# A change to a kernel

A Trainium2 kernel in raw Bass. Each change is traced through the code before it is run; then its result is given, and at the end why.

## The inputs

From the reference program:

~~~python
D_MODEL = 1024
BATCH = 1
SEQ = 256
DEPTH = 2
QBLK = 128
NORM_EPS = 1e-6
ROPE_BASE = 10000.0
MAX_POS_OFFSET = 4096
A_HEADS = 8
A_HEAD_DIM = 64
IDX_HEADS = 4
IDX_DIM = 64
DSA_TOPK = 256
A_WIDTH = A_HEADS * A_HEAD_DIM
B_HEADS = 4
B_QK_DIM = 64
B_V_DIM = 128
RET_CHUNK = 128
B_WIDTH = B_HEADS * B_V_DIM
C_HEADS = 4
C_QK_DIM = 64
C_V_DIM = 128
C_WIDTH = C_HEADS * C_V_DIM
D_HEADS = 8
D_NOPE_DIM = 64
D_ROPE_DIM = 32
D_V_DIM = 64
D_Q_LORA = 256
D_KV_LORA = 128
D_WIDTH = D_HEADS * D_V_DIM
EVEN_MIX_WIDTH = A_WIDTH + B_WIDTH
ODD_MIX_WIDTH = C_WIDTH + D_WIDTH
EVEN_WIDTHS = (A_WIDTH, A_WIDTH, A_WIDTH, A_WIDTH,
               IDX_HEADS * IDX_DIM, IDX_DIM, IDX_HEADS,
               B_HEADS * B_QK_DIM, B_HEADS * B_QK_DIM,
               B_WIDTH, B_WIDTH)
ODD_WIDTHS = (C_HEADS * 2 * C_QK_DIM, C_HEADS * 2 * C_QK_DIM,
              C_WIDTH, C_WIDTH,
              D_Q_LORA, D_KV_LORA, D_ROPE_DIM, D_WIDTH)
EVEN_IN = sum(EVEN_WIDTHS)
N_MEM = 256
def setup_inputs(seed=0):
    out = dict(first_inputs(seed))
    for name, value in second_inputs(seed + 1).items():
        if name != "x":
            out[name + "_2"] = value
    return out
def setup_inputs(seed=0):
    import zlib
    import numpy as np
    out = dict(_drawn_inputs(seed))
    spreads = {}
    factors = {'diff_subln': 4.51,
     'mla_q_norm': 8.0,
     'mla_kv_norm': 8.0,
     'a_cmp_pe_k_2': 8.0,
     'a_cmp_pe_v_2': 8.0,
     'b_w_mem_kv_2': 2.913,
     'ffn_conv_b_2': 8.0}
    for name, (base, spread) in spreads.items():
        noise = np.random.default_rng([zlib.crc32(name.encode()), seed]).standard_normal(out[name].shape)
        drawn = base * np.exp(spread * noise) if base else spread * noise
        out[name] = jnp.asarray(drawn.astype(out[name].dtype))
    for name, factor in factors.items():
        out[name] = (out[name] * factor).astype(out[name].dtype)
    return out
~~~

## The kernel

This version passes the check below. Parts that the changes do not touch are left out, as marked.

~~~python
import math
from contextlib import ExitStack
import numpy as np
import concourse.bass as bass
from concourse import mybir
F = mybir.dt.float32
R = mybir.dt.float32r
I32 = mybir.dt.int32
ALU = mybir.AluOpType
ACT = mybir.ActivationFunctionType
AX = mybir.AxisListType.X
P = 128
T = 256
# ... lines 14 to 27 left out
def stream_plan():
# ... lines 29 to 74 left out
    tiles("o_k", o, span(512, 512))
# ... lines 76 to 157 left out
class Tally:
# ... lines 159 to 162 left out
    def mark(self, topic, key, by):
        n = self.count.get(topic, 0) + by
# ... lines 165 to 173 left out
class Engine:
# ... lines 175 to 180 left out
    def wait_ge(self, topic, *key):
        t = self.tally
        if t.sems is None:
            return
        v = t.at[topic, key] if key else t.count.get(topic, 0)
        if v > self.seen.get(topic, 0):
            self.i.wait_ge(t.sems[topic], v)
            self.seen[topic] = v
    def sig(self, topic, *key, by=1):
        self.tally.mark(topic, key, by)
        return (self.tally.sems[topic] if self.tally.sems else None), by
    def fill(self, bank, *emptied_by):
        for step in self.emptied.get(bank, ()):
            self.wait_ge(*step)
        self.emptied[bank] = emptied_by
class Group:
    def __init__(self, g, kind, q, sides, W, h0, n, at, z=0):
        self.g, self.kind, self.q, self.sides, self.W, self.h0, self.n, self.at, self.z = g, kind, q, sides, W, h0, n, at, z
        self.nb = W // P
        self.turned = sides[0:1] if kind == "diff" else sides
        self.m = self.l = self.banks = self.slots = self.pts = self.out = None
        self.turn_banks = None
        self.slots_before = self.pts_before = None
    def column(self, side, c):
        if self.kind == "diff":
            return len(self.sides[0]) * side + c
        if self.kind == "nsa":
            h, z = self.sides[side][c]
            return 2 * (h - self.h0) + z
        return self.sides[side][c] - self.h0
def build(nc, inp, out_dram):
    with ExitStack() as ctx:
        _build(nc, ctx, inp, out_dram, stream_plan()[0])
def _build(nc, ctx, inp, out_dram, plan):
    def sb(name, shape, dt=F):
        return ctx.enter_context(nc.sbuf_tensor(name, shape, dt))
    raw = sb("raw", [P, NRAW, UNIT])
    whi = sb("whi", [P, NSPLIT, UNIT], R)
    wlo = sb("wlo", [P, NSPLIT, UNIT], R)
    x = sb("x", [P, 2, DM])
    rows = sb("rows", [P, 2, DM])
    thi = sb("thi", [P, 8, T], R)
    tlo = sb("tlo", [P, 8, T], R)
    r2 = sb("r2", [P, 2048], R)
    vecs = sb("vecs", [P, 2, DM])
    sm = sb("sm", [P, 6, 512])
    pt = sb("pt", [P, 4, 512])
    kmT = sb("kmT", [P, 2, 2, T])
    vm = sb("vm", [P, 2, 2, T])
    tb = sb("tb", [P, 12 * T])
    stat = sb("stat", [P, 1024])
    ident = sb("ident", [P, P])
    scaled = sb("scaled", [P, P])
    tri = sb("tri", [P, T])
    relb = sb("relb", [32, 12])
    cols = sb("cols", [P, 4])
    cmpmask = sb("cmpmask", [P, 2, 15])
    conv = sb("conv", [P, 2, 22, 4])
    w2 = sb("w2", [P, 2, 192])
    peT = sb("peT", [P, 2, 16])
    lamb = sb("lamb", [P, 256])
    small = sb("small", [P, 512])
    bc = sb("bc", [P, 512])
    nhalf = sb("nhalf", [P, 8])
# ... lines 245 to 251 stand in the diff
    hotrev = sm[0:32, 5, 0:384]
    ipos, fpos = small[:, 0:256].bitcast(I32), small[:, 256:512]
    csr = small[:, 0:256]
    subln, qkvn = bc[:, 0:128], bc[:, 128:512]
    bl = arena[0:12, AW - 384:AW]
    lamp = lamb[:, :].rearrange("p (a b n) -> p a b n", a=2, b=2)
    half = [slice(0, 512), slice(512, 1024)]
    ghi = r2[:, 0:1024].rearrange("p (s n) -> p s n", s=2)
    glo = r2[:, 1024:2048].rearrange("p (s n) -> p s n", s=2)
    l2hi = r2[:, 0:768].rearrange("p (k n) -> p k n", k=3)
    l2lo = r2[:, 768:1536].rearrange("p (k n) -> p k n", k=3)
    r2hi = r2[:, 0:1024].rearrange("p (k n) -> p k n", k=4)
    r2lo = r2[:, 1024:2048].rearrange("p (k n) -> p k n", k=4)
    class Area:
        def __init__(self):
            self.at = 0
        def get(self, *shape):
            n = int(np.prod(shape))
            v = arena[:, self.at:self.at + n]
            self.at += n
            assert self.at <= AW, self.at
            if len(shape) == 2:
                v = v.rearrange("p (a b) -> p a b", a=shape[0])
            if len(shape) == 3:
                v = v.rearrange("p (a b c) -> p a b c", a=shape[0], b=shape[1])
            return v
    stats = {}
    def st(key, n):
        if key not in stats:
            at = sum(m for _, m in stats.values())
            assert at + n <= 1024
            stats[key] = (at, n)
        at = stats[key][0]
        return stat[:, at:at + n]
    A = Area()
    E = dict(qT=A.get(4, T), kT=A.get(4, T), iqT=A.get(2, T), ikT=A.get(T), iw=A.get(2, 4), av=A.get(2, 512),
             bv=A.get(2, 512), ag=A.get(2, 512), pre=A.get(4, T), post=A.get(4, T), sc=A.get(384),
             dmask=A.get(384), rtmp=A.get(2, T), mx8=A.get(2, 8))
    E["bg"] = E["pre"].rearrange("p k n -> p (k n)").rearrange("p (q n) -> p q n", q=2)
    A = Area()
    O = dict(qT=A.get(4, T), kT=A.get(4, T), vv=A.get(2, 512), dg=A.get(2, 512), qf=A.get(8, T),
             kr=A.get(T), dv=A.get(2, 512), ltmp=A.get(T), kf=A.get(8, T))
    O["cg"] = O["qf"][:, 0:4, :].rearrange("p k n -> p (k n)").rearrange("p (q n) -> p q n", q=2)
    O["lrows"] = O["kf"][:, 0:3, :].rearrange("p a n -> p (a n)").rearrange("p (a n) -> p a n", a=2)
    A = Area()
    N = dict(qT=A.get(6, T), qmT=A.get(2, T), kc2=A.get(T), vc2=A.get(T), kk=A.get(2, T), vsw=A.get(2, 128),
             gte=A.get(2, 36), blk=A.get(2, 16, 15), hid=A.get(2, 16), hrep=A.get(2, 128),
             vbd=A.get(4, 64), kcmp=A.get(32), pc=A.get(2, 384), pcT=A.get(2, 384), more=A.get(6, 512))
    N["hrow"], N["otmp"] = N["pcT"].rearrange("p q n -> p (q n)")[:, 0:512], arena[:, 2048:2560]
    A = Area()
    M = dict(qT=A.get(6, T), kT=A.get(6, T), vv=A.get(2, 768), qmT=A.get(2, T), more=A.get(6, 512))
    A = Area()
    FFN = dict(apad=A.get(2, 2 * 258), cvt=A.get(2, 512), gf=A.get(2, 512), up0=A.get(2, 512))
    U, unit_name = {}, []
    for u, p in enumerate(plan):
        U.setdefault(p["name"], []).append(u)
        unit_name.append(p["name"])
# ... lines 309 to 320 left out
    TILED = ("mk0", "mk1", "e_idx", "e_rot", "e_q", "e_k", "o_q", "o_kr", "o_k", "a_c", "a_qm", "a_q", "b_qm", "b_k", "b_q")
# ... lines 322 to 354 left out
    in_turn(*both("o_lora"), *both("o_v"), *each("o_q"), *each("o_kr"), *[("o_uq", i) for i in range(4)],
            *[("o_ukv", i) for i in range(4)], *each("o_k"), *both("o_dg"), *both("o_cg"))
# ... lines 357 to 360 left out
    def group(kind, q, sides, h0, n, at, W=None, z=0):
# ... lines 362 to 414 left out
    EVEN += woven(slots, (0, [[("rt", 0, 1)], [("rt", 0, 2)], [("rt", 1, 0)], [("rt", 1, 1)], [("rt", 1, 2)], [("rt", 2, 0)], [], [], [("brow",)]]), (2, [[("iw",)], [("score", 0)], [("score", 1)]]), (5, [[("top", k)] for k in range(8)] + [[("top_mask",)]]),
# ... lines 416 to 437 left out
    slots += tile_steps("o_k") + chunk_steps("o_dg") + chunk_steps("o_cg")
# ... lines 439 to 474 left out
    after = {2: [("log", m0)], 3: [("log", m1)], 4: turn_of(m0), 5: turn_of(m1) + done(m0) + [("log", g2)], 6: done(m1), 7: [("mix", "b", 0)] + turn_of(g2),
             8: done(g2), 9: [("log", g3)], 10: [("log", g4)], 11: turn_of(g3), 12: turn_of(g4) + done(g3), 13: done(g4), 14: [("mix", "b", 1)],
             15: [("log", g5)]}
# ... lines 478 to 483 left out
    def sp_loads(s, units):
        for u in units:
# ... lines 486 to 493 left out
            s.i.dma_start(raw[:, u % NRAW, 0:n], src).then_inc(*s.sig(f"raw{u % NRAW}", u, by=16))
# ... lines 495 to 506 left out
    def dve_split(d, upto):
        for u in due(d, upto - 1):
            j, n = split_no[u] % NSPLIT, plan[u]["len"]
            d.wait_ge("hi", u)
            d.i.tensor_tensor(wlo[:, j, 0:n], raw[:, u % NRAW, 0:n], whi[:, j, 0:n].bitcast(F), ALU.subtract).then_inc(*d.sig("lo", u))
# ... lines 512 to 581 left out
    def dve_rows_t(d, k, q):
        for i in range(2):
            b, c = 2 * q + i, slice(q * P, q * P + P)
            d.wait_ge("thi", k, b)
            d.i.tensor_tensor(tlo[:, 4 * i:4 * i + 4, c], ps[:, 4 + b, :].rearrange("p (k n) -> p k n", k=4),
                              thi[:, 4 * i:4 * i + 4, c].bitcast(F), ALU.subtract).then_inc(*d.sig("tlo", k, b))
# ... lines 588 to 600 left out
    def dve_mix(d, s, i):
        hi, lo, n = mixed(2 * i)
        d.wait_ge("mix_hi", s, i)
        d.i.tensor_tensor(lo[:, n:n + 2, :], ps[:, 6, :].rearrange("p (k n) -> p k n", k=2), hi[:, n:n + 2, :].bitcast(F), ALU.subtract
# ... lines 605 to 640 left out
    def mask_of(g, side, c):
# ... lines 642 to 644 left out
        if g.kind in ("nsa", "moba"):
            h = cell[0] if g.kind == "nsa" else cell
            return TB[:, h, 128:256] if g.q == 0 else TB[:, h, :]
# ... lines 648 to 661 left out
    def pe_log(p, g):
# ... lines 663 to 665 left out
            p.wait_ge("ev", "e_k", h1 // 2)
        elif g.kind == "mla":
            p.wait_ge("evd", "o_uq", h1 // 2)
            p.wait_ge("ev", "o_ukv", 1)
            p.wait_ge("ev", "krep")
        elif g.kind == "diff":
            p.wait_ge("ev", "o_q", h1)
            p.wait_ge("ev", "o_k", h1)
        elif g.kind == "mem":
            p.wait_ge("ev", ("a_qm", "b_qm")[g.z], 1)
            p.wait_ge("ev", f"mk{g.z}", 1)
        elif g.kind == "nsa":
            p.wait_ge("ev", "a_q", h1 // 2)
            p.wait_ge("ev", "a_c", 1)
        else:
            p.wait_ge("ev", "b_q", h1 // 2)
            p.wait_ge("ev", "b_k", h1 // 2)
        for s in range(2):
            p.fill(g.banks[s], ("exp" if g.kind == "mem" else "mask", g.g))
        for c in range(len(g.sides[0])):
            for s in range(2):
                q_, k_ = scores(g, s, c)
                mm = p.i.matmul(ps[:, g.banks[s], c * g.W:c * g.W + g.W], q_, k_, start=True, stop=True)
        mm.then_inc(*p.sig("log", g.g))
    def pe_turn(p, g, side):
        p.wait_ge("mul" if g.kind == "diff" else "exp", g.g)
        bank = g.turn_banks[(g.g + side) % len(g.turn_banks)]
        p.fill(bank, ("pt_dve" if side else "pt_act", g.g))
        for k in range(len(g.turned[side]) * g.nb):
            mm = p.i.transpose(ps[:, bank, k * P:k * P + P], g.slots[side][:, k * P:k * P + P], ident[:, :])
        mm.then_inc(*p.sig("turn", g.g, side))
    def pe_val(p, g):
        for s in range(len(g.turned)):
            p.wait_ge("pt_dve" if s else "pt_act", g.g)
        if g.kind == "dsa":
            p.wait_ge("ev", "e_av", 1)
        elif g.kind == "mla":
            p.wait_ge("evd", "o_ukv", 3)
        elif g.kind == "diff":
            p.wait_ge("ev", "o_v", 1)
        elif g.kind == "mem":
            p.wait_ge("evd", f"mv{g.z}", 1)
        elif g.kind == "nsa":
            p.wait_ge("evd", "a_v", 1)
        else:
            p.wait_ge("ev", "b_v0" if g.h0 < 8 else "b_v1", 1)
        p.fill(g.out, ("fin", g.g))
        wide = P if g.kind == "diff" else 64
        for s, cells in enumerate(g.turned):
            for c in range(len(cells)):
                o = g.column(s, c) * wide
                for y in range(g.nb):
                    k = (c * g.nb + y) * P
                    mm = p.i.matmul(ps[:, g.out, o:o + wide], g.pts[s][:, k:k + P], value(g, s, c, y), start=y == 0, stop=y == g.nb - 1)
        mm.then_inc(*p.sig("val", g.g))
    def dve_mask(d, g):
        n, W = len(g.sides[0]), g.W
# ... lines 723 to 729 stand in the diff
            d.wait_ge("turn", g.slots_before.g, len(g.slots_before.turned) - 1)
        d.wait_ge("log", g.g)
        scale = 96.0 ** -0.5 if g.kind == "mla" else 1.0
        for s in range(2):
            if g.kind == "mem":
                mx = d.i.tensor_reduce(g.m[:, s * n:s * n + n], ps[:, g.banks[s], 0:n * W].rearrange("p (h w) -> p h w", h=n), AX,
                                       ALU.max, negate=True)
                continue
            for c in range(n):
                mx = d.i.tensor_tensor_reduce(g.slots[s][:, c * W:c * W + W], ps[:, g.banks[s], c * W:c * W + W], mask_of(g, s, c),
                                              -scale, 3e38, ALU.add, ALU.min, g.m[:, s * n + c:s * n + c + 1])
        mx.then_inc(*d.sig("mask", g.g))
    def act_exp(a, g):
        n, W = len(g.sides[0]), g.W
        a.wait_ge("mask", g.g)
        if g.kind == "mem" and g.slots_before is not None:
            a.wait_ge("turn", g.slots_before.g, 1)
        for s in range(2):
            for c in range(n):
                o, l = g.slots[s][:, c * W:c * W + W], g.column(s, c)
                i = ps[:, g.banks[s], c * W:c * W + W] if g.kind == "mem" else o
                ex = a.i.activation(o, i, ACT.Exp, bias=g.m[:, s * n + c:s * n + c + 1], scale=1.0 if g.kind == "mem" else -1.0,
                                    accum_out=g.l[:, l:l + 1])
        ex.then_inc(*a.sig("exp", g.g))
    def dve_mul(d, g):
        n, W = len(g.sides[0]), g.W
        d.wait_ge("exp", g.g)
        d.i.reciprocal(g.l, g.l).then_inc(*d.sig("dve"))
        d.wait_ge("lam", "d")
        d.wait_ge("dve")
        d.i.tensor_scalar(g.l[:, n:2 * n], g.l[:, n:2 * n], st("lam", 4)[:, 3:4], None, ALU.mult).then_inc(*d.sig("dve"))
        for c in range(n):
            p1 = g.slots[0][:, c * W:c * W + W]
            mu = d.i.tensor_scalar(p1, p1, g.l[:, c:c + 1], None, ALU.mult)
        mu.then_inc(*d.sig("dve"))
        d.wait_ge("dve")
        for c in range(n):
            p1, p2 = g.slots[0][:, c * W:c * W + W], g.slots[1][:, c * W:c * W + W]
            mu = d.i.scalar_tensor_tensor(p1, p2, g.l[:, n + c:n + c + 1], p1, ALU.mult, ALU.add)
        mu.then_inc(*d.sig("mul", g.g))
    def act_pt(a, g, side):
        if side == 0:
            n, bank = len(g.turned[0]) * g.W, g.turn_banks[g.g % len(g.turn_banks)]
            if g.pts_before is not None:
                a.wait_ge("val", g.pts_before.g)
            a.wait_ge("turn", g.g, 0)
            a.i.activation(g.pts[0][:, 0:n], ps[:, bank, 0:n], ACT.Copy).then_inc(*a.sig("pt_act", g.g))
    def dve_pt(d, g, side):
        if side == 1:
            n, bank = len(g.turned[1]) * g.W, g.turn_banks[(g.g + 1) % len(g.turn_banks)]
            if g.pts_before is not None:
                d.wait_ge("val", g.pts_before.g)
            d.wait_ge("turn", g.g, 1)
            d.i.tensor_copy(g.pts[1][:, 0:n], ps[:, bank, 0:n]).then_inc(*d.sig("pt_dve", g.g))
    def dve_fin(d, g):
        n = g.n
        out = rows[:, g.q, g.at:g.at + n * 64].rearrange("p (h d) -> p h d", h=n)
# ... lines 787 to 794 left out
        elif g.kind == "nsa":
# ... lines 796 to 804 left out
            d.i.tensor_tensor(both_.rearrange("p (c d) -> p c d", d=64), ps[:, g.out, 0:2 * n * 64].rearrange("p (c d) -> p c d", d=64),
                              l.unsqueeze(2).to_broadcast([P, 2 * n, 64]), ALU.mult).then_inc(*d.sig("dve"))
# ... lines 807 to 809 left out
        else:
            d.i.reciprocal(g.l[:, 0:n], g.l[:, 0:n]).then_inc(*d.sig("dve"))
            d.wait_ge("dve")
            f = d.i.tensor_tensor(out, ps[:, g.out, 0:n * 64].rearrange("p (h d) -> p h d", h=n),
                                  g.l[:, 0:n].unsqueeze(2).to_broadcast([P, n, 64]), ALU.mult)
# ... lines 815 to 826 left out
    def act_vec(a, i):
        a.i.dma_start(vecs[:, i % 2, :], inp["vecs"][i:i + 1, :].partition_broadcast(P).rearrange("p a n -> p (a n)")
                      ).then_inc(*a.sig(f"vec{i % 2}", i, by=16))
# ... lines 830 to 875 left out
        dve_vec(d, gname)
        d.wait_ge("var", s, q)
        for n in range(2):
            d.i.scalar_tensor_tensor(rows[:, q, half[n]], ps[:, 2 * q + n, :], ag[:, 0:1], vec(gname)[:, half[n]],
                                     ALU.subtract, ALU.mult).then_inc(*d.sig("normed", s, q, n))
        dve_vec(d, bname)
        d.wait_ge("root", s, q)
        for n in range(2):
            d.wait_ge("normed", s, q, n)
            d.i.scalar_tensor_tensor(x[:, q, half[n]], rows[:, q, half[n]], ag[:, 1:2], vec(bname)[:, half[n]],
                                     ALU.mult, ALU.add).then_inc(*d.sig("xw", s, q, n))
    def pool_layer_norm(g, s, q):
        pool_root(g, st(f"bag{s}{q}", 2)[:, 1:2], LN_EPS, (s, q), "var", s, q)
    START = [("tile", "mk0", 0), ("rms", 0), ("tile", "mk0", 1), ("tile", "mk1", 0), ("rms", 1), ("tile", "mk1", 1)]
    START += by_rows("mv0", 0) + by_rows("mv1", 0) + [("T", 1, 0)] + by_rows("mv0", 1) + [("rt", 0, 0)] + by_rows("mv1", 1)
    def sp_start(s):
        s.i.dma_start(ident[:, :], inp["ident"]).then_inc(*s.sig("c_ident", "all", by=16))
        for q in range(2):
            s.i.dma_start(rows[:, q, :], inp["mem"][q * P:q * P + P, :]).then_inc(*s.sig(f"c_mem{q}", "all", by=16))
        sp_loads(s, range(0, 2))
        s.i.dma_start(x[:, :, :], inp["x"].rearrange("(b p) d -> p b d", p=P)).then_inc(*s.sig("c_x", "all", by=16))
        sp_loads(s, range(2, 7))
        s.i.dma_start(ipos, broadcast("pos")).then_inc(*s.sig("c_even", "pos", by=16))
        s.i.dma_start(cols[:, :], inp["cols"]).then_inc(*s.sig("c_even", "cols", by=16))
        s.i.dma_start(tri[:, :], inp["tri"]).then_inc(*s.sig("c_even", "tri", by=16))
        s.i.dma_start(hotrev, inp["hotrev"]).then_inc(*s.sig("c_bias", "hotrev", by=16))
        s.i.dma_start(relb[:, :], inp["relb"]).then_inc(*s.sig("c_bias", "relb", by=16))
        sp_loads(s, range(7, 12))
        s.i.dma_start(tb[:, 0:1536], inp["decay"]).then_inc(*s.sig("c_decay", "all", by=16))
        s.i.dma_start(lamb[:, :], broadcast("lam")).then_inc(*s.sig("c_odd", "lam", by=16))
        s.i.dma_start(bc[:, :], broadcast("lnorm")).then_inc(*s.sig("c_odd", "all", by=16))
        s.i.dma_start(cmpmask[:, :, :].rearrange("p b n -> p (b n)"), inp["cmpmask"]).then_inc(*s.sig("c_nsa", "mask", by=16))
        s.i.dma_start(w2[:, :, :].rearrange("p a n -> p (a n)"), inp["w2"]).then_inc(*s.sig("c_nsa", "w2", by=16))
        s.i.dma_start(peT[:, :, :].rearrange("p a n -> p (a n)"), inp["pe"]).then_inc(*s.sig("c_nsa", "all", by=16))
        s.i.dma_start(conv[:, :, :, :].rearrange("p a b n -> p (a b n)"), inp["conv"]).then_inc(*s.sig("c_conv", "all", by=16))
    def pe_start(p):
        p.wait_ge("c_ident", "all")
        for q in range(2):
            if q == 0:
                pe_warm(p, 8, 7)
            p.wait_ge(f"c_mem{q}", "all")
            pe_rows_t(p, 0, q)
        pe_warm(p, 8, 3)
        p.wait_ge("tlo", 0, 3)
        for what, *a in START:
            if what == "tile":
                pe_tile(p, *a, ("ev", *a))
            elif what == "chunk":
                pe_chunk(p, *a, ("evd", a[0], a[2]))
            elif what == "T":
                pe_rows_t(p, *a)
    def act_rotation(a, z):
        ang, rr = E["post"][:, 0, :], E["post"][:, 2, :]
        a.wait_ge("turned_angle", z)
        a.i.activation(ang, rr, ACT.Abs).then_inc(*a.sig("abs", z))
        a.i.activation(rot[:, 2 * z + 1, :], rr, ACT.Sin).then_inc(*a.sig("sin", z))
        a.wait_ge("cos_angle", z)
        a.i.activation(rot[:, 2 * z, :], ang, ACT.Sin).then_inc(*a.sig("cos", z))
# ... lines 934 to 940 stand in the diff
        act_vec(a, 0)
        for q in range(2):
            act_rows_t(a, 0, q)
        act_split(a, AHEAD - 1)
        a.wait_ge("c_x", "all")
        a.wait_ge("tp", 0, 3)
        for q in range(2):
            act_squares(a, "pre0", q)
        for what, *k in START:
            if what in ("tile", "chunk"):
                u, q = unit_of(what, k)
                act_split(a, ahead(u, q))
            if what == "tile":
                a.wait_ge("lin", *k)
                a.i.activation(kmT[:, int(k[0][2]), k[1], :], ps[:, BANK[k[0], k[1]], 0:T], ACT.Copy).then_inc(*a.sig("ev", *k))
            elif what == "T":
                act_rows_t(a, *k)
            elif what == "rms" and k[0] == 1:
                a.wait_ge("hrow", "pre0", 1, 1)
                for i in range(1, 3):
                    act_vec(a, i)
    C1, C2 = 6.28125, 0.0019350051879882812
    C3 = 2 * math.pi - C1 - C2
    MAGIC = 12582912.0
    def dve_rotation(d, z, k):
        ang, kk, rr = (E["post"][:, n, :] for n in range(3))
        if z == 0 and k == 0:
            d.wait_ge("c_even", "tri")
            d.i.tensor_copy(fpos, ipos).then_inc(*d.sig("angle"))
        if k == 0 and z < 2:
            if z:
                d.wait_ge("cos", 0)
            d.wait_ge("angle")
            d.i.tensor_scalar(ang, fpos, cols[:, z:z + 1], None, ALU.mult).then_inc(*d.sig("angle"))
            d.wait_ge("angle")
            d.i.tensor_scalar(kk, ang, 1.0 / (2 * math.pi), MAGIC, ALU.mult, ALU.add).then_inc(*d.sig("angle"))
            d.wait_ge("angle")
            d.i.tensor_scalar(kk, kk, MAGIC, None, ALU.subtract).then_inc(*d.sig("angle"))
        elif k == 1:
            for n, c in enumerate((C1, C2, C3)):
                d.wait_ge("angle")
                d.i.scalar_tensor_tensor(rr, kk, -c, rr if n else ang, ALU.mult, ALU.add).then_inc(*d.sig("angle"))
            d.wait_ge("angle")
            d.i.tensor_scalar(rr, rr, 3.1415925, -3.1415925, ALU.min, ALU.max).then_inc(*d.sig("turned_angle", z))
        elif k == 2:
            d.wait_ge("abs", z)
            d.i.tensor_scalar(ang, ang, -1.0, math.pi / 2, ALU.mult, ALU.add).then_inc(*d.sig("cos_angle", z))
        else:
            d.wait_ge("cos", 1)
            d.i.tensor_scalar(rot[:, 3, :], rot[:, 3, :], cols[:, 2:3], None, ALU.mult).then_inc(*d.sig("rot", 0))
            d.wait_ge("rot", 0)
            for o, y in ((64, 2), (96, 3)):
                d.i.tensor_copy(csr[o:o + 32, :], rot[o:o + 32, y, :]).then_inc(*d.sig("rot", o))
    def dve_start(d):
        for q in range(2):
            dve_rows_t(d, 0, q)
        for what, *a in START:
            if what in ("tile", "chunk"):
# ... lines 999 to 1009 left out
    def pool_start(g):
        g.i.memset(nhalf[:, :], -0.5).then_inc(*g.sig("nhalf", 0))
        g.i.memset(bl[:, 256:384], NEG).then_inc(*g.sig("bl_neg", 0))
# ... lines 1013 to 1017 left out
    def pe_even(p):
        for what, *a in EVEN:
# ... lines 1020 to 1074 left out
            elif what == "brow":
                p.wait_ge("c_bias", "relb")
                p.fill(3, ("brow", 0))
                p.i.matmul(ps[0:12, 3, 0:384], relb[:, :], hotrev, start=True, stop=True).then_inc(*p.sig("brow_t", 0))
    def act_even(a):
        for what, *k in EVEN:
# ... lines 1081 to 1117 left out
            elif what == "brow":
# ... lines 1119 to 1123 left out
    def dve_even(d):
# ... lines 1125 to 1127 left out
        for what, *a in EVEN:
# ... lines 1129 to 1201 left out
            elif what == "brow":
                d.wait_ge("brow_t", 0)
                d.i.tensor_copy(bl[:, 0:256], ps[0:12, 3, 0:256]).then_inc(*d.sig("brow", 0))
# ... lines 1205 to 1207 left out
    def pool_even(g):
        for what, *a in EVEN:
# ... lines 1210 to 1215 left out
            elif what == "rope":
                z, y = a[0] // 2, a[0] % 2
                if a[0] == 0:
                    g.wait_ge("ev", "e_rot", 3)
                    g.wait_ge("iwT", 0)
                    g.wait_ge("rot", 0)
                x1, x2 = E["pre"][:, 2 * z, :], E["pre"][:, 2 * z + 1, :]
                c1, c2 = (rot[:, 0, :], rot[:, 1, :]) if y == 0 else (rot[:, 1, :], rot[:, 0, :])
# ... lines 1224 to 1230 left out
    def pe_odd(p):
        for what, *a in ODD:
            if what == "T":
                pe_rows_t(p, *a)
            elif what == "tile":
                pe_tile(p, *a, ("kr", 1) if a[0] == "o_kr" else ("ev", *a))
# ... lines 1237 to 1247 left out
                p.wait_ge("l2lo", 1)
                for t in range(4):
                    i, c = 2 * a[0] + t // 2, slice(t * P, t * P + P)
                    b = BANK["o_uq", i]
                    if t % 2 == 0:
                        p.fill(b, ("ev", "o_uq", i), ("evd", "o_uq", i))
                    o = ps[:, b, (t % 2) * T:(t % 2) * T + T]
                    for k in range(2):
                        p.i.matmul(o, wh[:, k, c], l2hi[:, k, :], start=k == 0, stop=False)
                        p.i.matmul(o, wh[:, k, c], l2lo[:, k, :], start=False, stop=False)
                        mm = p.i.matmul(o, wl[:, k, c], l2hi[:, k, :], start=False, stop=k == 1)
                    if t % 2:
                        mm.then_inc(*p.sig("lin", "o_uq", i))
            elif what == "ukv":
                wh, wl = pe_weights(p, U["o_ukv"][0])
                for t in range(4):
                    i, c = t // 2, slice(t * P, t * P + P)
                    b = BANK["o_ukv", i]
                    if t % 2 == 0:
                        p.fill(b, ("ev", "o_ukv", i))
                    o = ps[:, b, (t % 2) * T:(t % 2) * T + T]
                    p.i.matmul(o, wh[:, 0, c], l2hi[:, 2, :], start=True, stop=False)
                    p.i.matmul(o, wh[:, 0, c], l2lo[:, 2, :], start=False, stop=False)
                    mm = p.i.matmul(o, wl[:, 0, c], l2hi[:, 2, :], start=False, stop=True)
                    if t % 2:
                        mm.then_inc(*p.sig("lin", "o_ukv", i))
                for q in range(2):
                    b, c = BANK["o_ukv", 2 + q], slice(q * P, q * P + P)
                    p.fill(b, ("evd", "o_ukv", 2 + q))
                    p.i.matmul(ps[:, b, :], l2hi[:, 2, c], wh[:, 0, 512:1024], start=True, stop=False)
                    p.i.matmul(ps[:, b, :], l2hi[:, 2, c], wl[:, 0, 512:1024], start=False, stop=False)
                    p.i.matmul(ps[:, b, :], l2lo[:, 2, c], wh[:, 0, 512:1024], start=False, stop=True).then_inc(*p.sig("lin", "o_ukv", 2 + q))
            elif what == "log":
                pe_log(p, *a)
            elif what == "turn":
                pe_turn(p, *a)
            elif what == "val":
                pe_val(p, *a)
            elif what == "mix":
                for q in range(2):
                    p.wait_ge("gated", "d" if a[1] < 2 else "c", q)
                pe_mix(p, *a)
            elif what == "proj":
                pe_project(p, *a, False)
    def act_odd(a):
        for what, *k in ODD:
            w = unit_of(what, k)
            if w:
                act_split(a, ahead(*w))
            if what == "T":
                act_rows_t(a, *k)
                if k[1] == 1:
                    a.wait_ge("normed", "e", 1, 1)
                    act_vec(a, 3)
                    a.wait_ge("hrow", "pre1", 1, 1)
                    act_vec(a, 4)
            elif what == "tile" and k[0] != "o_kr":
                name, t = k
# ... lines 1306 to 1319 stand in the diff
                    for y in range(2 if q else 0):
                        a.wait_ge("lin", name, y)
                        for z, (c, n) in enumerate(((0, 256), (256, 128))):
                            sq = a.i.activation(O["lrows"][:, y, c:c + n], ps[:, BANK[name, y], c:c + n], ACT.Square, scale=n ** -0.5,
                                                accum_out=st(f"lora{y}", 2)[:, z:z + 1])
                        sq.then_inc(*a.sig("sq", "lora", y))
                else:
                    a.wait_ge("lin", name, q)
                    a.i.activation(O["vv" if name == "o_v" else name[2:]][:, q, :], ps[:, BANK[name, q], :],
                                   ACT.Copy if name == "o_v" else ACT.Silu).then_inc(*a.sig("ev", name, q))
            elif what == "lam":
                a.wait_ge("lam", "b")
                a.i.activation(st("lam", 4)[:, 0:2], st("lam", 4)[:, 0:2], ACT.Exp).then_inc(*a.sig("lam_exp", 0))
            elif what == "l2":
                for q in range(2):
                    a.wait_ge("l2t", q)
                    a.i.activation(l2hi[:, :, q * P:q * P + P], ps[:, 4 + q, 0:384].rearrange("p (k n) -> p k n", k=3), ACT.Copy
                                   ).then_inc(*a.sig("l2hi", q))
            elif what == "uq":
                for i in (2 * k[0], 2 * k[0] + 1):
                    a.wait_ge("lin", "o_uq", i)
                    a.i.activation(O["qf"][0:64, 2 * i:2 * i + 2, :], ps[0:64, BANK["o_uq", i], :].rearrange("p (t n) -> p t n", t=2), ACT.Copy
                                   ).then_inc(*a.sig("ev", "o_uq", i))
            elif what == "ukv":
                for i in range(2):
                    pv = ps[:, BANK["o_ukv", i], :].rearrange("p (t n) -> p t n", t=2)
                    a.wait_ge("lin", "o_ukv", i)
                    a.i.activation(O["kf"][0:64, 4 * i:4 * i + 4:2, :], pv[0:64, :, :], ACT.Copy).then_inc(*a.sig("ev", "o_ukv", "even", i))
                    a.i.activation(O["kf"][0:64, 4 * i + 1:4 * i + 4:2, :], pv[64:128, :, :], ACT.Copy).then_inc(*a.sig("ev", "o_ukv", i))
            elif what == "log":
                act_exp(a, *k)
            elif what == "turn":
                act_pt(a, *k)
            elif what == "fin":
                act_fin(a, *k)
            elif what == "mix":
                act_mix(a, *k)
            elif what == "norm":
                act_post_norm(a, "o", "post1", k[1])
    def dve_odd(d):
        lam = st("lam", 4)
        for what, *k in ODD:
            w = unit_of(what, k)
            if w:
                dve_split(d, ahead(*w))
            if what == "T":
                dve_rows_t(d, *k)
            elif what == "chunk" and k[0] == "o_lora" and k[1] == len(U["o_lora"]) - 1 and k[2] == 1:
                for q in range(2):
                    ss = st(f"lora{q}", 2)
                    d.wait_ge("c_odd", "all")
                    d.wait_ge("root", "lora", q)
                    for z, (c, n) in enumerate(((0, 256), (256, 128))):
                        y = d.i.scalar_tensor_tensor(O["lrows"][:, q, c:c + n], ps[:, BANK["o_lora", q], c:c + n], ss[:, z:z + 1],
                                                     qkvn[:, c:c + n], ALU.mult, ALU.mult)
                    y.then_inc(*d.sig("lora", q))
            elif what == "tile" and k[0] == "o_kr":
                b = BANK["o_kr", 0]
                d.wait_ge("lin", "o_kr", 0)
                d.i.tensor_tensor(O["kr"][0:64, :], ps[0:64, b, 0:T], rot[0:64, 2, :], ALU.mult).then_inc(*d.sig("kr", 0))
                d.i.tensor_tensor(O["ltmp"][0:64, :], ps[64:128, b, 0:T], rot[64:128, 3, :], ALU.mult).then_inc(*d.sig("kr", 1))
                d.wait_ge("kr", 1)
                d.i.tensor_tensor(O["kr"][64:128, :], O["kr"][0:64, :], O["ltmp"][0:64, :], ALU.add).then_inc(*d.sig("kr", 2))
            elif what == "uq":
                for i in (2 * k[0], 2 * k[0] + 1):
                    d.wait_ge("lin", "o_uq", i)
                    d.i.tensor_tensor(O["qf"][64:128, 2 * i:2 * i + 2, :], ps[64:128, BANK["o_uq", i], :].rearrange("p (t n) -> p t n", t=2),
                                      csr[64:128, :].unsqueeze(1).to_broadcast([64, 2, T]), ALU.mult).then_inc(*d.sig("evd", "o_uq", i))
# ... lines 1388 to 1404 left out
            elif what == "l2":
                for q in range(2):
                    d.wait_ge("l2hi", q)
                    c = slice(q * P, q * P + P)
                    d.i.tensor_tensor(l2lo[:, :, c], ps[:, 4 + q, 0:384].rearrange("p (k n) -> p k n", k=3), l2hi[:, :, c].bitcast(F),
# ... lines 1410 to 1551 left out
                a.i.activation(N["hrow"][0:15, :], ps[0:15, 2, :], ACT.Gelu_apprx_tanh).then_inc(*a.sig("hidr", 0))
            elif what == "cmp":
                lg = N["pc"].rearrange("p q (h n) -> p (q h) n", h=12)[:, :, 0:15]
                a.wait_ge("cmp_less", 0)
                a.i.activation(lg, lg, ACT.Exp).then_inc(*a.sig("cmp_exp", 0))
            elif what == "cmpt":
                q = k[0]
                a.wait_ge("pcTt", q)
                a.i.activation(N["pcT"][:, q, :], ps[:, 5, 0:384], ACT.Copy).then_inc(*a.sig("pcT", q))
            elif what == "log":
                act_exp(a, *k)
            elif what == "turn":
                act_pt(a, *k)
            elif what == "mix":
                act_mix(a, *k)
    def dve_nsa(d):
        for what, *k in NSA:
            w = unit_of(what, k)
            if w:
                dve_split(d, ahead(*w))
            if what == "T":
                dve_rows_t(d, *k)
            elif what == "chunk" and k[1] == len(U["a_v"]) - 1 and k[2] == 1:
                for q in range(2):
                    d.wait_ge("lin", "a_v", q)
                    d.i.tensor_copy(N["vsw"][:, q, :], ps[:, BANK["a_v", q], 0:128]).then_inc(*d.sig("evd", "a_v", q))
                for q in range(2):
                    d.wait_ge("ev", "a_v", q)
                    d.i.tensor_scalar(N["gte"][:, q, :], N["gte"][:, q, :], 1.0, None, ALU.add).then_inc(*d.sig("dve"))
                    d.wait_ge("dve")
                    d.i.reciprocal(N["gte"][:, q, :], N["gte"][:, q, :]).then_inc(*d.sig("gate", q))
            elif what == "blocks":
                d.wait_ge("c_nsa", "all")
                d.wait_ge("ev", "a_c", 0)
                for z in range(2):
                    for j in range(2):
                        win = N[("kc2", "vc2")[z]][:, 16 * j:16 * j + 240].rearrange("p (n j two) -> p j n two", two=2, j=8)[:, :, :, 0]
                        d.i.tensor_tensor(N["blk"][:, z, 8 * j:8 * j + 8, :], win,
                                          peT[:, z, 8 * j:8 * j + 8].unsqueeze(2).to_broadcast([P, 8, 15]), ALU.add
                                          ).then_inc(*d.sig("blk", z, j))
            elif what == "comp" and k[0] == 2:
                d.wait_ge("hidt", 0)
                d.i.tensor_copy(N["hid"][:, :, 0:15], ps[:, 2, 0:32].rearrange("p (c n) -> p c n", c=2)[:, :, 0:15]).then_inc(*d.sig("hid", 0))
                d.wait_ge("zero", 1)
                for c in range(2):
                    d.i.tensor_copy(N["hrep"][:, c, :].rearrange("p (r n) -> p r n", r=4)[:, :, 0:15],
                                    ps[:, 2, 32 + 16 * c:47 + 16 * c].unsqueeze(1).to_broadcast([P, 4, 15])).then_inc(*d.sig("hrep", c))
            elif what == "comp" and k[0] == 3:
                d.wait_ge("kc", 0)
                d.wait_ge("zero", 3)
                for o in range(2):
                    d.i.tensor_copy(N["kcmp"][64 * o:64 * o + 64, 16 * o:16 * o + 15], ps[64 * o:64 * o + 64, 2, 0:15]
                                    ).then_inc(*d.sig("kcmp", o))
                for o in range(4):
                    d.i.tensor_copy(N["vbd"][32 * o:32 * o + 32, o, :], ps[32 * o:32 * o + 32, 2, 64:128]).then_inc(*d.sig("kcmp", 2 + o))
            elif what == "cmp":
                lg4 = N["pc"].rearrange("p q (h n) -> p q h n", h=12)[:, :, :, 0:15]
                lg = N["pc"].rearrange("p q (h n) -> p (q h) n", h=12)[:, :, 0:15]
# ... lines 1610 to 1616 stand in the diff
                d.i.tensor_tensor(lg4[:, 1], sc[:, 1, :, 0:15], TB[:, :, 31:256:16], ALU.add).then_inc(*d.sig("cmp_in", 0))
                d.wait_ge("cmp_in", 0)
                d.i.tensor_reduce(m, lg, AX, ALU.max).then_inc(*d.sig("dve"))
                d.wait_ge("dve")
                d.i.tensor_tensor(lg, lg, m.unsqueeze(2).to_broadcast([P, 24, 15]), ALU.subtract).then_inc(*d.sig("cmp_less", 0))
                d.wait_ge("cmp_exp", 0)
                for q in range(2):
                    mu = d.i.tensor_tensor(lg4[:, q], lg4[:, q], cmpmask[:, q, :].unsqueeze(1).to_broadcast([P, 12, 15]), ALU.mult)
                mu.then_inc(*d.sig("dve"))
                d.wait_ge("dve")
                d.i.tensor_reduce(l, lg, AX, ALU.add).then_inc(*d.sig("dve"))
                d.wait_ge("dve")
                d.i.tensor_scalar(l, l, 1e-30, None, ALU.max).then_inc(*d.sig("dve"))
                d.wait_ge("dve")
                d.i.reciprocal(l, l).then_inc(*d.sig("dve"))
                d.wait_ge("dve")
                d.wait_ge("gate", 1)
                l3 = l.rearrange("p (q h) -> p q h", q=2)
                d.i.tensor_tensor(l3, l3, N["gte"][:, :, 0:36:3], ALU.mult).then_inc(*d.sig("dve"))
                d.wait_ge("dve")
                d.i.tensor_tensor(lg, lg, l.unsqueeze(2).to_broadcast([P, 24, 15]), ALU.mult).then_inc(*d.sig("pc", 0))
            elif what == "cmpo":
                y = k[0]
                d.wait_ge("cmpv", y)
                d.wait_ge("fin", nsa[3 * y + 2].g)
                v = rows[:, :, T * y:T * y + T]
                d.i.tensor_tensor(v, v, ps[:, 5, :].rearrange("p (q n) -> p q n", q=2), ALU.add).then_inc(*d.sig("cmpo", y))
            elif what == "log":
                dve_mask(d, *k)
            elif what == "turn":
                dve_pt(d, *k)
            elif what == "fin":
                dve_fin(d, *k)
            elif what == "mix":
                dve_mix(d, *k)
            elif what == "norm":
                dve_layer_norm(d, "a", "g10", "b10", k[1], "proj", "a", k[1])
    def pool_nsa(g):
        g.wait_ge("xw", "o", 1, 1)
        for k, v in enumerate((N["pc"], N["hrep"], N["vbd"], N["kcmp"])):
            g.i.memset(v, 0.0).then_inc(*g.sig("zero", k))
        g.wait_ge("zero", 0)
        g.i.memset(N["pc"][:, 0, :].rearrange("p (h n) -> p h n", h=12)[:, :, 7:15], NEG).then_inc(*g.sig("zero", 4))
        for what, *k in NSA:
            if what == "norm":
                pool_layer_norm(g, "a", k[1])
    def feed(l):
        n, k = f"f_in{l}_0", (7, 10)[l]
        out = [("add_x", 0)] + by_rows(n, 0) + [("T", k, 1), ("add_x", 1)] + by_rows(n, 1)
        for j in range(1, 11):
            first = j == 1
            out += [("up", j, 0)] + [("jt",)] * first + [("up", j, 1)] + [("conv", 0)] * first + [("up", j, 2)] + [("acts", 0)] * first
            out += [("conv", j), ("up", j, 3)] + [("halves", 0)] * first
            if j > 1:
                out += [("down", j - 2, 0, 0), ("acts", j), ("down", j - 2, 0, 1), ("down", j - 2, 1, 0), ("down", j - 2, 1, 1)]
            else:
                out.append(("acts", j))
            out.append(("halves", j))
# ... lines 1675 to 1795 left out
    def dve_halves(d, l, j):
        s = j % 2
        d.wait_ge("ghi", l, j)
        d.i.tensor_tensor(glo[:, s, :], FFN["gf"][:, s, :], ghi[:, s, :].bitcast(F), ALU.subtract).then_inc(*d.sig("glo", l, j))
# ... lines 1800 to 1923 left out
    def sp_program(s):
        sp_start(s)
        sp_loads(s, range(12, len(plan)))
        for q in range(2):
            for n in range(2):
                s.wait_ge("xw", "f1", q, n)
                s.i.dma_start(out_dram[q * P:q * P + P, half[n]], x[:, q, half[n]]).then_inc(*s.sig("stored", q, n, by=16))
# ... lines 1931 to 1977 left out
def kernel(**inputs):
# ... lines 1979 to 1982 left out
    aps = {k[3:]: nc.dram_tensor(k, v.shape, mybir.dt.from_np(v.dtype), kind="ExternalInput").ap()
           for k, v in arrays.items()}
    out = nc.dram_tensor("out_0", (T, DM), F, kind="ExternalOutput").ap()
# ... lines 1986 to 1988 left out
~~~

## The check

Each version is built for the chip and then run in the instruction-level simulator with its race detector on. The run must end, and the outputs must be finite and agree with the reference within bounds. A version can fail by a data race, a semaphore race, a deadlock, NaN or inf, wrong values, a read of memory that it has not written, or a refusal by the build. The simulator fills memory that was never written with NaN and refuses most reads of bytes that still belong to an earlier tile. The race detector takes semaphore waits and drains, with what follows from them, as order. Queue order serves between TensorE's matmuls and transposes, except in the row-tile case below; on another engine it does not order a compute instruction's write after an earlier compute instruction's read, whatever the distance. It also counts as data races, when nothing orders them, two engines on one PSUM bank and 32-partition quadrant, reads included; two matmuls from different row tiles of one tiling mode into one bank and quadrant; and two Pool instructions in which different Q7 cores both read or both write the same 16 partitions, the cores being counted from each operand's start partition. A wait on an engine's compute instruction covers its earlier compute instructions. Most reads of SBUF or PSUM bytes last written under another tensor's name are refused, padding included.

## Change 1, to the kernel above

~~~diff
--- before.py
+++ after.py
@@ -245,7 +245,7 @@
     AW = 9728
     arena = sb("arena", [P, AW])
     ps = ctx.enter_context(nc.psum_tensor("ps", [P, 8, 512], F))
-    brow = nc.dram_tensor("brow", [12, P * 385], F, kind="Internal").ap()
+    brow = nc.dram_tensor("brow", [12, 16 * 392], F, kind="Internal").ap()
     decay = tb[:, 0:1536].rearrange("p (h n) -> p h n", h=4)
     rot = tb[:, 1536:2560].rearrange("p (k n) -> p k n", k=4)
     TB = tb[:, :].rearrange("p (h n) -> p h n", h=12)
@@ -723,7 +723,7 @@
         if g.kind == "dsa":
             d.wait_ge("dmask", 1)
         elif g.kind in ("nsa", "moba"):
-            d.wait_ge("tbl", 0)
+            d.wait_ge("tbl", 7)
         elif g.kind != "mem":
             d.wait_ge("c_even", "tri")
         if g.kind != "mem" and g.slots_before is not None:
@@ -934,7 +934,7 @@
     def act_brow(a):
         a.wait_ge("brow", 0)
         a.wait_ge("bl_neg", 0)
-        a.i.dma_start(bass.AP(brow.tensor, 0, [[P * 385, 12], [385, P], [1, 384]]), bl.unsqueeze(1).to_broadcast([12, P, 384])
+        a.i.dma_start(bass.AP(brow.tensor, 0, [[16 * 392, 12], [392, 16], [1, 384]]), bl.unsqueeze(1).to_broadcast([12, 16, 384])
                       ).then_inc(*a.sig("brow_w", 0, by=16))
     def act_start(a):
         a.wait_ge("c_mem1", "all")
@@ -1306,14 +1306,17 @@
                 a.wait_ge("lin", name, t)
                 a.i.activation(O[name[2] + "T"][:, t, :], ps[:, BANK[name, t], 0:T], ACT.Copy, scale=0.125 if name == "o_q" else 1.0
                                ).then_inc(*a.sig("ev", name, t))
+                for j in (2 * t, 2 * t + 1) if name == "o_k" else ():
+                    a.wait_ge("brow_w", 0)
+                    a.wait_ge("rot", 96)
+                    a.wait_ge("kr", 2)
+                    a.i.dma_start(TB[j:P:8, :, :], bass.AP(brow.tensor, 127 - j, [[384, 16], [16 * 392, 12], [1, T]])
+                                  ).then_inc(*a.sig("tbl", j, by=16))
             elif what == "tile":
                 a.wait_ge("l2t", 1)
-                a.wait_ge("brow_w", 0)
                 a.wait_ge("kr", 2)
                 a.i.activation(O["kf"][64:128, :, :], O["kr"][64:128, :].unsqueeze(1).to_broadcast([64, 8, T]), ACT.Copy
                                ).then_inc(*a.sig("ev", "krep"))
-                a.wait_ge("rot", 96)
-                a.i.dma_start(TB, bass.AP(brow.tensor, 127, [[384, P], [P * 385, 12], [1, T]])).then_inc(*a.sig("tbl", 0, by=16))
             elif what == "chunk" and k[1] == len(U[k[0]]) - 1:
                 name, _, q = k
                 if name == "o_lora":
@@ -1610,7 +1613,7 @@
                 m, l = st("cm", 24), st("cl", 24)
                 d.wait_ge("zero", 0)
                 d.wait_ge("zero", 4)
-                d.wait_ge("tbl", 0)
+                d.wait_ge("tbl", 7)
                 d.wait_ge("cmp", 0)
                 sc = ps[:, 2, 0:384].rearrange("p (q h n) -> p q h n", q=2, h=12)
                 d.i.tensor_tensor(lg4[:, 0, :, 0:7], sc[:, 0, :, 0:7], TB[:, :, 159:256:16], ALU.add)
~~~

### Trace

1. The hunks in order.
   - DRAM `brow` shrinks from [12, 128*385] to [12, 16*392].
   - `dve_mask` for nsa/moba waits on `tbl` key 7 instead of 0.
   - `act_brow` writes 16 copies of `bl` at stride 392 instead of 128 at stride 385.
   - `act_odd`, tile branch: each `o_k` tile t issues two DMAs, j = 2t and 2t+1, into `TB[j:P:8]`. They follow waits on `brow_w`, `rot` 96 and `kr` 2, and each adds 16 to `tbl`.
   - `act_odd`, `o_kr` branch: the waits on `brow_w` 0 and `rot` 96 and the single TB DMA go. The waits on `l2t` 1 and `kr` 2 and the krep activation stay.
   - `dve_nsa` cmp waits on `tbl` 7.

2. Do the new DRAM indices deliver the old values? Formerly brow[h, 385r+c] = bl[h,c]. Partition p read 127+384p+t = 385p+(127-p+t), that is bl[127-p+t].
   - Now brow[h, 392r+c] = bl[h,c] for r 0..15. DMA j, row i, serves partition p = j+8i and reads 127-j+384i+t = 392i+(127-j-8i+t) = 392i+(127-p+t).
   - First trip, j=0, i=0: c runs 127..382.
   - Middle trip, j=3, i=7, p=59: start 124+2688=2812 = 392*7+68, and 127-59=68.
   - Last trip, j=7, i=15, p=127: start 120+5760=5880 = 392*15+0, so c runs 0..255.
   - c never passes 382, so the 8 unwritten words per row (c 384..391) are never read. The highest read within a head is 5760+127+255=6142, below 6272. The head stride 16*392 agrees on both sides. The values are identical.

3. Are the DMA shapes sound? The destination `TB[j:P:8, :, :]` has 16 partitions, 12 heads and 256 columns. The source is [384,16],[16*392,12],[1,256], the same shape. Partitions are stepped in dim 0 only, which is the dimension from which the Trainium skill's DMA rules say the queue takes the partition. The residues j = 0..7 mod 8 are disjoint and cover all 128 partitions. The write side is 12 x 16 x 384 on both ends. Nothing illegal appears.

4. Does `wait_ge("tbl", 7)` mean all eight DMAs? `span(512, 512)` gives `o_k` four tiles of 128 columns, and t = 0..3 issues j = 0,1 | 2,3 | 4,5 | 6,7. If the tiles run in order, key 7 is marked at 8*16 = 128, the full total. The Trainium skill's DMA page warns about intermediate values when DMAs share a semaphore. Here only the full sum is waited for, so partial landings of several DMAs cannot satisfy it. The body of `tile_steps` is left out, but `each("o_k")` in `in_turn` is the natural order.

5. Are old readers of `tb` ordered before the new writes? TB covers decay (0..1535) and rot (1536..2559).
   - The csr copies read rot and signal `rot` 96, which is waited on.
   - The `o_kr` reads of rot precede `kr` 2 on DVE, also waited on.
   - Both waits stand before the DMAs, which move later than the old one. These rot reads therefore stay covered. The even-phase readers sit largely in lines left out, but the DMA keeps the `kr` wait that guarded it before.
   - In the `o_k` branch ACT cannot stall for ever on these, since their producers stand earlier in the DVE stream.

6. What else did the removed `brow_w` wait guard? The DMA in `act_brow` also reads SBUF: `bl = arena[0:12, AW - 384:AW]`, columns 9344..9727 of partitions 0..11. Until `brow_w` reaches 16, that source is still in use. Which odd-phase tensor lies on those columns?
   - O is allocated in order: qT 0..1023, kT 1024..2047, vv 2048..3071, dg 3072..4095, qf 4096..6143, kr 6144..6399, dv 6400..7423, ltmp 7424..7679, kf 7680..9727.
   - kf has 8 heads of 256. Head 6 is 9216..9471 and head 7 is 9472..9727. Both overlap `bl` in columns.

7. Who writes kf on partitions 0..11 in those heads? The krep activation writes `O["kf"][64:128, :, :]`, partitions 64 up, so it does not touch `bl`. `lrows` is kf heads 0..2, columns 7680..8447, also clear.
   - The `ukv` branch of `act_odd` writes `O["kf"][0:64, 4 * i:4 * i + 4:2, :]` and `O["kf"][0:64, 4 * i + 1:4 * i + 4:2, :]`.
   - For i=0 these are heads 0,2 and 1,3: no overlap.
   - For i=1 they are heads 4,6 and 5,7, on partitions 0..63. Head 6 overlaps bl in columns 9344..9471, and head 7 in 9472..9727, on partitions 0..11. This is a write after the DMA's read of the same bytes.

8. Does any wait order that write after the DMA read? Formerly the ACT program met `a.wait_ge("brow_w", 0)` in the `o_kr` tile branch. The listed bank order is `o_q`, `o_kr`, `o_uq`, `o_ukv`, `o_k`, so that wait came before `ukv`.
   - It now stands only in the `o_k` branch, after `ukv`.
   - Before the ukv write the printed ACT waits are `lin o_ukv`, `l2t`, `kr` and the like, all increments of PE and DVE work. The printed lines of those engines never wait on `brow_w`.
   - `brow_w` is incremented only by the DMA's completion. Issuing the DMA earlier from ACT gives no order either: the Trainium skill's DMA page makes the completion semaphore the ordering available to the author.
   - `a.wait_ge("brow", 0)` orders only the writing of `bl` before the DMA.

9. Could the even phase hold another wait on `brow_w`? Parts of `act_even` and the other engines are left out, and so is the weaving of ODD. No printed line has one. By elapsed time the DMA would be long finished, but the detector goes by waits, not by time. The order `ukv` before `o_k` agrees with `in_turn` and with `slots += tile_steps("o_k") + chunk_steps("o_dg")...`, which places `o_k` with the late dg and cg units.

10. Remaining places: the `tbl` readers in `dve_mask` and cmp use the full count. The DRAM read of `brow` follows the `brow_w` wait in the `o_k` branch. Neither fails.

11. Weighing: the address arithmetic, the count of 128 and the TB reuse hold. The moved `brow_w` wait leaves ACT's i=1 writes into kf heads 6 and 7, partitions 0..11, unordered against the DMA still entitled to read `bl`. The forecast is a data race in SBUF, reported at the ukv evacuation. The residual doubt is an unseen wait in the omitted lines, or an ODD order that differs from the listed one.

Verdict before the run: it fails with a data race (chance of passing: 9 in 100).

### Result

The version failed with a data race.

~~~text
RaceCondition: Single-core race (core 0)
WRITE(arena) without proper synchronization with prior op READ(arena) that updates s_brow_w to 16, but this WRITE only waited on s_brow_w >= 0. The prior op is SDMA packets on HWDGE queue of Activation (qActDynamicHW) engines 0,1,2,3,4,5,6,7,8,9,10,11 (#3 on engine 0).
Prior Instruction I-6857 : ACT DMACopy wait:S[s_bl_neg]>=1 out=[dt.float32@brow_set:[[392, 192], [1, 1], [1, 384]]] in=[dt.float32@arena_set+9344:[[9728, 12], [0, 16], [1, 384]]] queue=qActDynamicHW mode=Copy oob_is_err=True cce_op=AluOpType.bypass single_packet=False ant_dge_precooked=False  update:S[s_brow_w]+=16
Current Instruction I-7085 : ACT Activation wait:S[s_lin]>=46 out=[dt.float32@arena_set+8704:[[9728, 64], [512, 2], [1, 256]]] in=[dt.float32@ps_set+1024:[[4096, 64], [1, 512]], 0, 1, 0] func=ActivationFunctionType.Copy  update:S[s_ev]++1
~~~

## Trying a fix

Steps 7 and 8 found it: the write at `arena` 8704, stride 512, is the i=1 even-head `ukv` copy, reaching head 6 over `bl` at 9344. The ACT stream has no wait on `s_brow_w` before it. Restoring the `o_kr` wait covers both `ukv` copies and `krep`'s successors.

~~~diff
--- before.py
+++ after.py
@@ -1315,4 +1315,5 @@
             elif what == "tile":
                 a.wait_ge("l2t", 1)
+                a.wait_ge("brow_w", 0)
                 a.wait_ge("kr", 2)
                 a.i.activation(O["kf"][64:128, :, :], O["kr"][64:128, :].unsqueeze(1).to_broadcast([64, 8, T]), ACT.Copy
~~~

The full count of 16 now precedes every later ACT write to `kf`, odd heads 5 and 7 included, as in the passing kernel. The DMA was issued earlier on ACT and the wait stood here before, so no deadlock is added. The dropped `rot` 96 wait is covered by `kr` 2, a later DVE instruction. The residual risk is a second race around the later `TB` DMAs, or a left-out reader of `tbl` that still waits for key 0. Chance of passing: 88 in 100.

The patched version passed the check.

The run confirms that the restored wait removes the race and that no second fault was hidden; the patched version was not run on a chip. It is a cure, placed somewhat early: `krep` and the i=0 copies miss `bl`. It gives up deferring this wait past them; the eight loads stay deferred. The `rot` 96 wait left only the `o_kr` branch: `a.wait_ge("rot", 96)` stands in the `o_k` branch. There the second `brow_w` wait emits nothing, since `seen` already holds 16.

## Why change 1 failed

The deciding rule, that waits and drains order accesses and elapsed time does not, comes from the check. The Trainium skill's DMA page agrees that the completion semaphore is what orders a dependent access. Before change 1 the wait in the `o_kr` branch protected these columns.

On a chip a late DMA could store keys in `brow`. With many instructions between the two it has likely finished, but no run shows this.

The trace in hindsight. The forecast was right, and by the true cause. Step 6 decided it, by asking what else the removed wait guarded, and step 7 then found the write. Steps 6, 7 and 8 hold. Steps 4, 8 and 9 leaned on left-out lines: the body of `tile_steps` and the weaving of ODD. The result settles the doubt of step 9, since the detector saw no wait on `brow_w` before the write. The patched version keeps the stride of 392 and the eight loads and passes, which supports steps 2, 3 and 4.

To carry over. When a semaphore wait moves later past other work, list every buffer that the awaited DMA reads as well as what it writes, and check each write of them, and each read of what the DMA writes, between the old place and the new one against those columns and partitions. Include aliases in a shared arena and accesses by other engines that were ordered only through the moved wait.
